# A change to a kernel

A Trainium2 kernel in raw Bass. Each change is traced through the code before it is run; then its result is given, and at the end why.

## The inputs

From the reference program:

~~~python
D_MODEL = 1024
BATCH = 1
SEQ = 512
DEPTH = 2
HEAD_DIM = 64
ROPE_THETA = 10000.0
NORM_EPS = 1e-6
BLOCK = 128
NEG_INF = -1e30
A_Q_HEADS = 8
A_KV_HEADS = 2
A_HALF_WINDOW = 128
B_GROUPS = ((128, 1), (512, 4), (2048, 16))
B_HEADS_PER_GROUP = 4
MOE_GROUPS = 4
EXPERTS_PER_GROUP = 8
N_EXPERTS = MOE_GROUPS * EXPERTS_PER_GROUP
EXPERT_TOP_K = 2
D_EXPERT = 256
MOE_CHUNK = 1024
A_Q_DIM = A_Q_HEADS * HEAD_DIM
A_KV_DIM = A_KV_HEADS * HEAD_DIM
B_DIM = B_HEADS_PER_GROUP * HEAD_DIM
IN_SPLITS = [A_Q_DIM, A_KV_DIM, A_KV_DIM] + [B_DIM] * (3 * len(B_GROUPS)) + [D_MODEL, D_MODEL]
D_IN = sum(IN_SPLITS)
IN_OFFSETS = [int(v) for v in np.cumsum(IN_SPLITS)[:-1]]
kernel_name = 'hybrid_gqa_dilated_hmoe_encoder'
_drawn_inputs = setup_inputs
def setup_inputs(seed: int = 0) -> dict:
    key = jax.random.key(seed)
    ks = jax.random.split(key, 16)
    f32 = jnp.float32
    nrm = lambda k, shape, scale: jax.random.normal(k, shape, f32) * scale
    return {
        'x': jax.random.normal(ks[0], (BATCH, SEQ, D_MODEL), f32),
        'attn_norm_g': 1.0 + nrm(ks[1], (DEPTH, D_MODEL), 0.01),
        'w_in': nrm(ks[2], (DEPTH, D_MODEL, D_IN), D_MODEL ** -0.5),
        'a_sink': nrm(ks[3], (DEPTH, A_Q_HEADS), 0.5),
        'w_branch_a': nrm(ks[4], (DEPTH, A_Q_DIM, D_MODEL), A_Q_DIM ** -0.5),
        'w_branch_b': nrm(ks[5], (DEPTH, B_DIM, D_MODEL), B_DIM ** -0.5),
        'w_out': nrm(ks[6], (DEPTH, D_MODEL, D_MODEL), D_MODEL ** -0.5),
        'ffn_norm_g': 1.0 + nrm(ks[7], (DEPTH, D_MODEL), 0.01),
        'w_router_group': nrm(ks[8], (DEPTH, D_MODEL, MOE_GROUPS), D_MODEL ** -0.5),
        'b_router_group': nrm(ks[9], (DEPTH, MOE_GROUPS), 0.01),
        'w_router_expert': nrm(ks[10], (DEPTH, D_MODEL, N_EXPERTS), D_MODEL ** -0.5),
        'b_router_expert': nrm(ks[11], (DEPTH, N_EXPERTS), 0.01),
        'w_exp_gate': nrm(ks[12], (DEPTH, N_EXPERTS, D_MODEL, D_EXPERT), D_MODEL ** -0.5),
        'w_exp_up': nrm(ks[13], (DEPTH, N_EXPERTS, D_MODEL, D_EXPERT), D_MODEL ** -0.5),
        'w_exp_down': nrm(ks[14], (DEPTH, N_EXPERTS, D_EXPERT, D_MODEL), D_EXPERT ** -0.5),
        'final_norm_g': 1.0 + nrm(ks[15], (D_MODEL,), 0.01),
    }
def setup_inputs(seed=0):
    import zlib
    import numpy as np
    out = dict(_drawn_inputs(seed))
    spreads = {}
    factors = {'attn_norm_g': 3.298,
     'a_sink': 64.0,
     'b_router_expert': 2.694,
     'final_norm_g': 32.805,
     'b_router_group': 6.032}
    for name, (base, spread) in spreads.items():
        noise = np.random.default_rng([zlib.crc32(name.encode()), seed]).standard_normal(out[name].shape)
        drawn = base * np.exp(spread * noise) if base else spread * noise
        out[name] = __import__('jax').numpy.asarray(drawn.astype(out[name].dtype))
    for name, factor in factors.items():
        out[name] = (out[name] * factor).astype(out[name].dtype)
    return out
~~~

## The kernel

This version passes the check below. Parts that the changes do not touch are left out, as marked.

~~~python
import math
from contextlib import ExitStack
import concourse.bass as bass
from concourse import mybir
FP32 = mybir.dt.float32
F32R = mybir.dt.float32r
BF16 = mybir.dt.bfloat16
I32 = mybir.dt.int32
U32 = mybir.dt.uint32
ALU = mybir.AluOpType
ACT = mybir.ActivationFunctionType
AX = mybir.AxisListType
P = 128
T = 512
TT = T // P
D = 1024
KD = D // P
# ... lines 18 to 24 left out
CAP = 64
# ... lines 26 to 37 left out
QKV = [(b, kind, idx) for b, blk in enumerate(BLOCKS) for kind, idx in blk]
NQ = len(QKV)
# ... lines 40 to 46 left out
NSTEP_A, NSTEP_B = 16, 4
STEPS = NSTEP_A + 2 * NSTEP_B
NEEDS = {0: 0, NSTEP_A: 1, NSTEP_A + NSTEP_B: 2}
def attention_order():
    order, turned = [], [0]
    for i in range(BLOCK_AT[1] + 1):
        order.append(("tile", i))
        if i == 1:
            order.append(("turn", 0))
    order += [("scores", 0), ("scores", 1)]
    waiting, nxt = [BLOCK_AT[1]], BLOCK_AT[1] + 1
    order += [("turn", waiting.pop()), ("tile", nxt)]
    if QKV[nxt][1] == V:
        waiting.append(nxt)
    nxt += 1
    def next_tile():
        nonlocal nxt
        last = nxt
        if nxt < NQ:
            order.append(("tile", nxt))
            nxt += 1
        if waiting:
            order.append(("turn", waiting.pop(0)))
        if last < NQ and QKV[last][1] == V:
            waiting.append(last)
    for u in range(NSTEP_A):
        order.append(("transpose", u))
        next_tile()
        order.append(("scores", u + 2))
        order.append(("values", u))
    next_tile()
# ... lines 78 to 83 stand in the diff
            order.append(("values", u - 1))
        if u + 3 < STEPS:
            order.append(("scores", u + 3))
    order.append(("values", STEPS - 1))
    assert nxt == NQ and not waiting
    return order
ORDER = attention_order()
K_ORDER = [6, 7, 0, 1, 2, 3, 4, 5]
OUT_SLOT = [0, 1, 0, 1, 2, 3, 0, 1]
HALVES = [(0, 0), (1, 0), (0, 1), (1, 1), (2, 0), (3, 0), (2, 1), (3, 1)]
# ... lines 94 to 98 left out
MA, MB = 3 * P, T + 2 * P
def hybrid_encoder(nc, x_in, stream, gu_w, dn_w, params, g_rows, consts, masks, out):
    L = stream.shape[0]
    y_rows = nc.dram_tensor("y_rows", (2 * T, D), FP32, kind="Internal").ap()
    h2_rows = nc.dram_tensor("h2_rows", (T, D), FP32, kind="Internal").ap()
# ... lines 104 to 107 left out
    KB = 1024
    base = after(nc.sbuf_base)
    R_X, R_C, R_W, R_H, R_Q, R_S = (base + n * KB for n in (0, 16, 31, 79, 135, 183))
    x = at("x", R_X, [TT, D], FP32)
# ... lines 112 to 130 left out
    gu = [at(f"gu{i}", r, [2, KD, 2 * FE], FP32) for i, r in enumerate((R_W, R_H, R_Q))]
    dn = [at(f"dn{i}", r + 32 * KB, [2, 2, D], FP32) for i, r in enumerate((R_W, R_H, R_Q))]
# ... lines 133 to 144 left out
    prob = [at(f"prob{i}", a, [2, MB], FP32) for i, a in enumerate((R_Q + 30 * KB, R_Q + 36 * KB, R_W + 34 * KB))]
    pt = [at(f"pt{i}", a, [2, MB], FP32) for i, a in enumerate((R_Q + 42 * KB, R_W + 40 * KB))]
# ... lines 147 to 150 left out
    xn = at("xn", R_Q, [TT, D], FP32)
    g_row = at("g_row", R_Q + 40 * KB, [D], FP32)
    yld = at("yld", R_Q, [2, TT, D], FP32)
# ... lines 154 to 167 left out
    mask_f32 = at("mask_f32", R_W, [MA + TT * T + 2 * P], FP32)
# ... lines 169 to 194 left out
    ss, ms, rs = small[:, 0:4], small[:, 4:8], small[:, 8:12]
# ... lines 196 to 204 left out
    with ctx:
# ... lines 206 to 208 left out
        def sems(*names):
            return [sem(n) for n in names]
        cst_ld, par_ld, gr_ld = sems("cst_ld", "par_ld", "gr_ld")
        x_ld = sems(*(f"x_ld{t}" for t in range(TT)))
        raw_ld = sems("raw_ld0", "raw_ld1")
        hi_ok, lo_ok, w_used = sems("hi_ok", "lo_ok", "w_used")
        x_ok, sq_ok, ms_ok, rt_ok, rs_ok, xt_ok = sems("x_ok", "sq_ok", "ms_ok", "rt_ok", "rs_ok", "xt_ok")
        xn_ok = sems(*(f"xn_ok{t}" for t in range(TT)))
        hhi_ok, hlo_ok = sems("hhi_ok", "hlo_ok")
        pj_act, pj_dve, sn_ok, rope_ok, vt_ok, v_ok = sems("pj_act", "pj_dve", "sn_ok", "rope_ok", "vt_ok", "v_ok")
        sw_ld = sems("sw_ld0", "sw_ld1")
        sc_ok, mx_ok, ex_ok, pr_ok, tr_ok = sems("sc_ok", "mx_ok", "ex_ok", "pr_ok", "tr_ok")
        pta_ok, ptd_ok, pv_ok, ohi_ok, olo_ok = sems("pta_ok", "ptd_ok", "pv_ok", "ohi_ok", "olo_ok")
        sig_ok, br_ok, sum_ok, mhi_ok, mlo_ok = sems("sig_ok", "br_ok", "sum_ok", "mhi_ok", "mlo_ok")
        om_ok, xo_ok = sems("om_ok", "xo_ok")
        xtr_ok, xtra_ok, xtrd_ok = sems("xtr_ok", "xtra_ok", "xtrd_ok")
        h2_ok, sqa_ok, rs2_ok = sems("h2_ok", "sqa_ok", "rs2_ok")
        h2_st = sems("h2_st0", "h2_st1")
        lg_ok, rd_ok, ra_ok, rk_ok, rank_ok, cnt_ok, route_ok = sems(
            "lg_ok", "rd_ok", "ra_ok", "rk_ok", "rank_ok", "cnt_ok", "route_ok")
        first_gu, first_dn = sems("first_gu0", "first_gu1"), sems("first_dn0", "first_dn1")
        gu_ld, dn_ld = sems(*(f"gu_ld{i}" for i in range(RING))), sems(*(f"dn_ld{i}" for i in range(RING)))
        gu_part = {p: sems(*(f"gu_part{p}_{q}" for q in range(n))) for p, n in PARTS.items()}
        dn_part = {p: sems(*(f"dn_part{p}_{f}" for f in range(2))) for p in PARTS}
        gu_free = sem("gu_free")
        sel_ok, inf_ok, ix_ok, xgt_ok, xtd_ok = sems("sel_ok", "inf_ok", "ix_ok", "xgt_ok", "xtd_ok")
        xg_ld, ysc = sems("xg_ld0", "xg_ld1"), sems("ysc0", "ysc1")
# ... lines 236 to 242 stand in the diff
        MASK_PARTS = ((ysc[0], 0, MA), (ysc[1], MA, MA + 2 * T), (ov_sc, MA + 2 * T, MA + TT * T + 2 * P))
        def need(eng, s, value):
            eng.wait_ge(s, value + ahead[s])
        held = {e.engine: sem(f"held_{n}") for n, e in
                (("sp", nc.sync), ("act", nc.scalar), ("pe", nc.tensor), ("dve", nc.vector), ("pool", nc.gpsimd))}
        block = ctx.enter_context(nc.Block())
# ... lines 249 to 264 left out
        def _(sp):
            for t in range(TT):
                sp.dma_start(x[:, t, :], x_in[t * P:(t + 1) * P, :]).then_inc(x_ld[t], 16)
            def load_tile(l, i):
                if i >= 2:
                    need(sp, hi_ok, l * NT + i - 1)
                    need(sp, lo_ok, l * NT + i - 1)
                else:
                    need(sp, hi_ok, l * NT)
                    need(sp, lo_ok, l * NT)
                sp.dma_start(raw[:, i % 2, :], stream[bass.ds(l, 1), i, :, :].rearrange("o p n -> p (o n)")).then_inc(raw_ld[i % 2], 16)
            def load_gu(l, p):
                s = p % RING
                sp.dma_start(gu[s][:, :, :, :].rearrange("p e k n -> p e (k n)"),
                             gu_w[bass.ds(l * PAIRS + p, 1), :, :, :].rearrange("o e p n -> p (o e) n")).then_inc(gu_ld[s], 16)
            def load_dn(l, p):
                s = p % RING
                sp.dma_start(dn[s][:, :, :, :].rearrange("p e k n -> p e (k n)"),
                             dn_w[bass.ds(l * PAIRS + p, 1), :, :, :].rearrange("o e p n -> p (o e) n")).then_inc(dn_ld[s], 16)
            def load_gu_part(l, p, q):
                w = KD // PARTS[p]
                sp.dma_start(gu[p % RING][:, :, q * w:(q + 1) * w, :].rearrange("p e k n -> p e (k n)"),
                             gu_w[bass.ds(l * PAIRS + p, 1), :, :, q * w * 2 * FE:(q + 1) * w * 2 * FE].rearrange(
                                 "o e p n -> p (o e) n")).then_inc(gu_part[p][q], 16)
            def load_dn_part(l, p, f):
                sp.dma_start(dn[p % RING][:, :, f, :],
                             dn_w[bass.ds(l * PAIRS + p, 1), :, :, f * D:(f + 1) * D].rearrange("o e p n -> p (o e) n")).then_inc(dn_part[p][f], 16)
            def load_piece(l, p, n):
                if n < 8:
                    e, k = divmod(n, 4)
                    dst, src = gu[p][:, e, 2 * k:2 * k + 2, :].rearrange("p k n -> p (k n)"), gu_w[bass.ds(l * PAIRS + p, 1), e, :, k * D:(k + 1) * D]
                    done = first_gu[p]
                else:
                    e, f = divmod(n - 8, 2)
                    dst, src = dn[p][:, e, f, :], dn_w[bass.ds(l * PAIRS + p, 1), e, :, f * D:(f + 1) * D]
                    done = first_dn[p]
                sp.dma_start(dst, src.rearrange("o p n -> p (o n)")).then_inc(done, 16)
            def swap_halves(l, i):
                if QKV[i][1] == V:
                    return
                r = ROPES[i]
                hold(sp, pj_act, l * NQ + i + 1)
                if r >= 2:
                    sp.wait_ge(rope_ok, l * ROPES[NQ] + r - 1)
                for q in range(4):
# ... lines 310 to 317 stand in the diff
                        need(sp, pv_ok, (l + 1) * STEPS)
                    if NQ + 3 <= i < NQ + 3 + 12:
                        load_piece(l, 0, i - NQ - 3)
                    if i == NQ + NGATE + 2:
                        sp.wait_ge(w_used, l * NT + NQ + NGATE)
                    if NQ + NGATE + 2 <= i < NQ + NGATE + 6:
                        for n in range(3):
                            load_piece(l, 1, 3 * (i - NQ - NGATE - 2) + n)
                for q in range(TT - 1):
                    sp.wait_ge(om_ok, l * (TT - 1) + q + 1)
                    load_gu_part(l, 2, q)
                sp.wait_ge(w_used, (l + 1) * NT)
                load_gu_part(l, 2, TT - 1)
                load_dn_part(l, 2, 0)
                for s in range(2):
                    sp.wait_ge(xg_ld[s], (l * (PAIRS // 2) + 1) * 16)
                load_dn_part(l, 2, 1)
                for q in range(3):
                    sp.wait_ge(gu_free, l * 3 + q + 1)
                    load_gu_part(l, 3, q)
                sp.wait_ge(gu_ok, l * PAIRS + 1)
                load_gu_part(l, 3, 3)
                sp.wait_ge(dn_ok, l * PAIRS + 1)
                load_dn_part(l, 3, 0)
                load_dn_part(l, 3, 1)
                for p in range(4, PAIRS):
                    sp.wait_ge(gu_ok, l * PAIRS + p - RING + 1)
# ... lines 345 to 349 left out
                    sp.wait_ge(dn_ok, l * PAIRS + p - RING + 1)
# ... lines 351 to 355 left out
                def more_experts(r, p, q):
                    sp.wait_ge(dn_ok, (l + 1) * PAIRS)
                    need(sp, ov_sc, q * 16)
                    sp.dma_start(gu[0][:, :, :, :].rearrange("p e k n -> p e (k n)"),
                                 gu_w[bass.ds(l * PAIRS + p, 1), :, :, :].rearrange("o e p n -> p (o e) n")).then_inc(ov_ld, 16)
                    sp.dma_start(dn[0][:, :, :, :].rearrange("p e k n -> p e (k n)"),
                                 dn_w[bass.ds(l * PAIRS + p, 1), :, :, :].rearrange("o e p n -> p (o e) n")).then_inc(ov_ld, 16)
                overflow(sp, l, more_experts)
                total = sp.value_load(rounds_i[0:1, bass.ds(2 * l + 3, 1)], min_val=0, max_val=7 * PAIRS * 2)
                need(sp, ov_sc, total * 16)
                if l + 1 < L:
                    sp.wait_ge(xgt_ok, (l + 1) * PAIRS)
                    sp.wait_ge(inf_ok, (l + 1) * PAIRS)
                    load_tile(l + 1, 0)
                    load_tile(l + 1, 1)
                for s in range(2):
                    need(sp, ysc[s], (l + 1) * (PAIRS // 2) * 16)
# ... lines 373 to 382 stand in the diff
        @block.tensor
        def _(pe):
            mm = nc.tensor.matmul
            def three(dst, a, b, start, stop):
                (ah, al), (bh, bl) = a, b
                mm(dst, ah, bh, start=start, stop=False)
                mm(dst, ah, bl, start=False, stop=False)
                return mm(dst, al, bh, start=False, stop=stop)
            def wt(i, k, n=P, s=None):
                s = i % 2 if s is None else s
# ... lines 393 to 400 left out
            pe.sem_inc(pv_ok, ahead[pv_ok])
            pe.wait_ge(cst_ld, 16)
            for l in range(L):
# ... lines 404 to 406 left out
                for t in range(TT):
                    pe.wait_ge(xn_ok[t], l + 1)
                    for k in range(KD):
                        last = nc.tensor.transpose(bank[k][:, t * P:(t + 1) * P], xn[:, t, k * P:(k + 1) * P], ident)
                    last.then_inc(xt_ok, 1)
                def qkv_tile(i, l=l):
# ... lines 413 to 416 left out
                    if i == 0:
                        for n, k in enumerate(K_ORDER):
# ... lines 419 to 423 left out
                def transpose_v(i, l=l):
# ... lines 425 to 429 left out
                    if before:
                        pe.wait_ge(ptd_ok, l * STEPS + len(before))
# ... lines 432 to 434 left out
                def scores(u, l=l):
                    if u < NSTEP_A and u % TT == 0:
                        pe.wait_ge(rope_ok, l * ROPES[NQ] + 2 + u // TT)
                    elif u in NEEDS:
                        end = BLOCK_AT[NEEDS[u]] + len(BLOCKS[NEEDS[u]])
                        pe.wait_ge(rope_ok, l * ROPES[NQ] + ROPES[end])
                    need(pe, mx_ok, l * STEPS + max(0, u - 1 if u < NSTEP_A else u))
                    for h in range(2):
                        rows = slice(h * DH, (h + 1) * DH)
                        if u < NSTEP_A:
# ... lines 445 to 448 left out
                    if u >= NSTEP_A:
# ... lines 450 to 452 left out
                        for h in range(2):
                            rows = slice(h * DH, (h + 1) * DH)
                            mm(bank[2 * h][:, :], qk[rows, 0, cols], qk[rows, 1, :], start=True, stop=True)
                        for g in (1, 2):
                            for h in range(2):
                                rows = slice(h * DH, (h + 1) * DH)
# ... lines 459 to 461 left out
                def transposes(u, l=l):
                    pe.wait_ge(pr_ok, l * STEPS + u + 1)
                    s = u % 3
                    if u > NSTEP_A:
                        pe.wait_ge(pta_ok, l * STEPS + u)
                        pe.wait_ge(ptd_ok, l * STEPS + u)
                    if u == NSTEP_A:
                        pe.wait_ge(pj_act, (l + 1) * NQ)
                    if u < NSTEP_A:
                        t = u % TT
                        n = min(TT, t + 2) - max(0, t - 1)
                        for h in range(2):
                            if h:
                                turned = sum(1 for what, i in ORDER[:ORDER.index(("transpose", u))] if what == "turn")
# ... lines 476 to 487 left out
                def values(u, l=l):
                    pe.wait_ge(pta_ok, l * STEPS + u + 1)
                    pe.wait_ge(ptd_ok, l * STEPS + u + 1)
# ... lines 491 to 498 left out
                    cols = slice(t * P, (t + 1) * P)
                    if u < NSTEP_A:
# ... lines 501 to 506 left out
                    for n, (v, c0) in enumerate(terms):
                        for h in range(2):
                            last = mm(bank[7][h * DH:(h + 1) * DH, cols], v(h), pt[u % 2][:, h, c0:c0 + P],
                                      start=n == 0, stop=n == len(terms) - 1)
                    last.then_inc(pv_ok, 1)
                def first_gate(g, l=l):
                    if g == 0:
                        need(pe, mx_ok, (l + 1) * STEPS)
                    need(pe, lo_ok, l * NT + NQ + g + 1)
                    project(bank[g][:, :], NQ + g).then_inc(w_used, 1)
# ... lines 517 to 523 stand in the diff
                    need(pe, br_ok, l * KD + it * 2 + half)
                    for gte in range(2):
                        need(pe, lo_ok, l * NT + it * 6 + i0 + gte + 1)
                        project(bank[b4 + gte][:, :], i0 + gte).then_inc(w_used, 1)
                def branch(it, half, l=l):
                    b4, i0 = 4 * half, NQ + 3 * half
                    need(pe, lo_ok, l * NT + it * 6 + i0 + 3)
# ... lines 531 to 558 left out
                def turn_x(n, l=l):
                    t, half = HALVES[n]
                    pe.wait_ge(xo_ok, l * 2 * TT + half * TT + t + 1)
                    if n >= 3:
                        pe.wait_ge(xtra_ok, l * NH + n - 2)
                    for j in range(4):
                        k = 4 * half + j
# ... lines 566 to 568 left out
                def router_logits(n, l=l):
                    t, half = HALVES[n]
# ... lines 571 to 577 left out
                    for j in range(4):
                        last = mm(bank[3 + t // 2][:, (t % 2) * NLOG:(t % 2 + 1) * NLOG], xtr[:, n % 2, j, :], wr[:, 4 * half + j, :],
# ... lines 580 to 648 left out
                def landed(first, later, n):
                    if n < 2:
                        pe.wait_ge(first[n], (l + 1) * (8 if first is first_gu else 4) * 16)
# ... lines 652 to 677 left out
                def down_pair(n):
# ... lines 679 to 682 left out
                    if n in PARTS:
                        for f in range(2):
                            pe.wait_ge(dn_part[n][f], (l + 1) * 16)
                            for half in range(2):
                                last = down_step(n % RING, half, f)
# ... lines 688 to 722 left out
        def _(act):
            run = nc.scalar.activation
            act.dma_start(cst[:, :], consts).then_inc(cst_ld, 16)
            act.sem_inc(hi_ok, ahead[hi_ok])
            act.sem_inc(sig_ok, ahead[sig_ok] + 2)
            def split_hi(l, i, it=0):
                act.wait_ge(raw_ld[i % 2], (l * (NT // 2) + it * 3 + i // 2 + 1) * 16)
                if i >= 2:
                    act.wait_ge(w_used, l * NT + it * 6 + i - 1)
                run(w_hi[i % 2][:, :], raw[:, i % 2, :], ACT.Copy).then_inc(hi_ok, 1)
            def split_out_hi(l, n):
                i, s = NQ + NGATE + n, OUT_SLOT[n]
                act.wait_ge(raw_ld[i % 2], (l * (NT // 2) + i // 2 + 1) * 16)
# ... lines 736 to 740 left out
            def square(t, l):
                act.wait_ge(x_ok, l * TT + t + 1)
                run(xn[:, t, :], x[:, t, :], ACT.Square, accum_out=ss[:, t:t + 1]).then_inc(sq_ok, 1)
            def root(t, n):
                act.wait_ge(ms_ok, n + 1)
                run(rs[:, t:t + 1], ms[:, t:t + 1], ACT.Sqrt).then_inc(rt_ok, 1)
            def scale_x(t, l):
                act.wait_ge(rs_ok, l * (TT - 1) + t + 1)
                run(xn[:, t, :], x[:, t, :], ACT.Identity, scale=rs[:, t:t + 1]).then_inc(xn_ok[t], 1)
# ... lines 750 to 760 stand in the diff
                root(TT - 1, 2 * l * TT + TT - 1)
                if l == 0:
                    split_hi(l, 0)
                scale_x(TT - 2, l)
                if l == 0:
                    split_hi(l, 1)
                act.wait_ge(par_ld, (l + 1) * 16)
# ... lines 768 to 770 left out
                def epilogue(i, l=l):
                    _b, kind, idx = QKV[i]
                    act.wait_ge(w_used, l * NT + i + 1)
                    src = bank[tile_bank(i)]
                    if kind == V:
                        n = VS[i]
                        if n >= 2:
                            act.wait_ge(vt_ok, l * VS[NQ] + n - 1)
                        if _b and idx:
                            run(in_order(vt[:, n % 2, :]), by_residue(src[:, :]), ACT.Copy).then_inc(pj_act, 1)
                        else:
                            run(vt[:, n % 2, :], src[:, :], ACT.Copy).then_inc(pj_act, 1)
                        return
                    r = ROPES[i]
                    if r >= 2:
                        act.wait_ge(pj_dve, l * ROPES[NQ] + r - 1)
                        act.wait_ge(sw_ld[r % 2], (l * SWAPS[r % 2] + r // 2) * 64)
                    run(pj[:, r % 2, :], src[:, :], ACT.Copy).then_inc(pj_act, 1)
                def width(u):
                    t = u % TT
                    return (min(TT, t + 2) - max(0, t - 1)) * P if u < NSTEP_A else MB
                def exps(u, l=l):
                    need(act, mx_ok, l * STEPS + u + 1)
                    s = u % 2
                    if u < NSTEP_A:
                        run(es[:, 2 * s:2 * s + 2], nm2[:, 2 * s:2 * s + 2], ACT.Exp)
                    for h in range(2):
                        p = prob[u % 3][:, h, 0:width(u)]
                        last = run(p, p, ACT.Exp, bias=nmx[:, 2 * s + h:2 * s + h + 1], scale=-1.0,
                                   accum_out=rsum[:, 2 * s + h:2 * s + h + 1])
                    last.then_inc(ex_ok, 1)
                def copy_pt(u, l=l):
                    act.wait_ge(tr_ok, l * STEPS + u + 1)
                    need(act, pv_ok, l * STEPS + max(0, u - 1))
                    if u < NSTEP_A:
                        run(pt[u % 2][:, 0, 0:width(u)], bank[4][:, 0:width(u)], ACT.Copy).then_inc(pta_ok, 1)
                    else:
                        run(pt[u % 2][:, 0, 0:T], bank[4][:, :], ACT.Copy)
                        run(pt[u % 2][:, :, T:MB], bank[6][:, :].rearrange("p (h n) -> p h n", h=2), ACT.Copy).then_inc(pta_ok, 1)
                def copy_o(pair, l=l):
                    need(act, pv_ok, l * STEPS + 4 * pair + 4)
                    if pair < 4:
# ... lines 813 to 831 stand in the diff
                        for gte in range(2):
                            act.wait_ge(w_used, l * NT + it * 6 + i0 + gte + 1)
                            if gte == 0:
                                need(act, br_ok, l * KD + it * 2 + half)
                            run(sg[:, half, gte, :], bank[4 * half + gte][:, :], ACT.Sigmoid).then_inc(sig_ok, 1)
                        split_hi(l, i0 + 3, it)
                        split_hi(l, i0 + 4, it)
                        act.wait_ge(sum_ok, l * KD + it * 2 + half + 1)
                        run(m_hi[:, :, bass.ds(it * 2 + half, 1), :].rearrange("p t o n -> p t (o n)"),
                            mab[:, half, 0, :].rearrange("p (t n) -> p t n", n=P), ACT.Copy).then_inc(mhi_ok, 1)
                        split_hi(l, i0 + 5, it)
                for n in range(3, NOUT):
                    split_out_hi(l, n)
                load_table()
# ... lines 846 to 859 left out
                def square_b(t, l=l):
# ... lines 861 to 863 left out
                    run(xn2[t % 2][:, T:D], x[:, t, T:D], ACT.Square, accum_out=ss[:, t:t + 1]).then_inc(sq_ok, 1)
                def h2_tile(t, l=l):
                    act.wait_ge(rs2_ok, l * TT + t + 1)
                    run(xn2[t % 2][:, :], x[:, t, :], ACT.Identity, scale=rs[:, t:t + 1]).then_inc(h2_ok, 1)
# ... lines 868 to 904 left out
                    run(sil[:, :], bank[0][:, 0:FE], ACT.Silu).then_inc(ov_sil, 1)
                overflow(act, l, more_experts)
                if l + 1 < L:
                    split_hi(l + 1, 0)
                    split_hi(l + 1, 1)
                load_table()
# ... lines 911 to 917 stand in the diff
            tt, ts, stt = v.tensor_tensor, v.tensor_scalar, v.scalar_tensor_tensor
            def masks_in():
                for s, _a, _b in MASK_PARTS:
                    dve.wait_ge(s, ahead[s])
# ... lines 922 to 927 stand in the diff
            ts(info[:, :, :, 1], c(C_TOK, TT).rearrange("p (t o) -> p t o", o=1).to_broadcast([P, TT, NE]), 0.0, None, ALU.add)
            for s in (lo_ok, mx_ok):
                dve.sem_inc(s, ahead[s])
            dve.sem_inc(br_ok, ahead[br_ok] + 1)
            v.drain()
            def split_lo(l, i, it=0):
                need(dve, hi_ok, l * NT + it * 6 + i + 1)
                tt(w_lo[i % 2][:, :], raw[:, i % 2, :], w_hi[i % 2][:, :].bitcast(FP32), ALU.subtract).then_inc(lo_ok, 1)
            def mean(t, n):
                one = slice(t, t + 1)
                dve.wait_ge(sq_ok, n + 1)
                ts(ms[:, one], ss[:, one], 1.0 / D, EPS, ALU.mult, ALU.add).then_inc(ms_ok, 1)
            def rstd(one, n):
                dve.wait_ge(rt_ok, n + 1)
                v.reciprocal(nt1[:, one], rs[:, one])
                v.drain()
                for t in range(one.start, one.stop):
                    t = slice(t, t + 1)
                    stt(nt2[:, t], nt1[:, t], nt1[:, t], ms[:, t], ALU.mult, ALU.mult)
                v.drain()
                ts(nt2[:, one], nt2[:, one], -0.5, 1.5, ALU.mult, ALU.add)
                v.drain()
                return tt(rs[:, one], nt1[:, one], nt2[:, one], ALU.mult)
            def split_out_lo(l, n):
                i, s = NQ + NGATE + n, OUT_SLOT[n]
                need(dve, hi_ok, l * NT + i + 1)
                tt(w_lo[s][:, :], raw[:, i % 2, :], w_hi[s][:, :].bitcast(FP32), ALU.subtract).then_inc(lo_ok, 1)
            def scale_x(t):
                ts(xn[:, t, :], x[:, t, :], rs[:, t:t + 1], None, ALU.mult).then_inc(xn_ok[t], 1)
            def last_two(l):
                n = 2 * l * TT
                rstd(slice(TT - 2, TT - 1), n + TT - 2).then_inc(rs_ok, 1)
                scale_x(1)
                mean(TT - 1, n + TT - 1)
                rstd(slice(TT - 1, TT), n + TT - 1)
                v.drain()
                scale_x(TT - 1)
            for t in range(TT):
                dve.wait_ge(x_ld[t], 16)
                dve.sem_inc(x_ok, 1)
                if 0 < t:
# ... lines 969 to 976 stand in the diff
                    split_lo(l, 0)
                    split_lo(l, 1)
                for n, k in enumerate(K_ORDER):
# ... lines 980 to 985 stand in the diff
                        return
                    r = ROPES[i]
                    dve.wait_ge(pj_act, l * NQ + i + 1)
                    if r >= 2:
                        dve.wait_ge(rope_ok, l * ROPES[NQ] + r - 1)
                    tt(rca[:, r % 2, :], pj[:, r % 2, :], c(C_COS, T), ALU.mult).then_inc(pj_dve, 1)
# ... lines 992 to 997 left out
                def maxima(u, l=l):
                    hold(dve, sc_ok, l * STEPS + u + 1)
                    s = u % 2
                    for h in range(2):
                        m = nmx[:, 2 * s + h:2 * s + h + 1]
                        if u < NSTEP_A:
# ... lines 1004 to 1009 left out
                        else:
                            r = (u - NSTEP_A) % TT
# ... lines 1012 to 1016 left out
                    v.drain()
                    two = slice(2 * s, 2 * s + 2)
                    if u < NSTEP_A:
                        tt(nm2[:, two], nmx[:, two], sink[:, 2 * j:2 * j + 2], ALU.add).then_inc(mx_ok, 1)
                    else:
                        tt(nmx[:, two], nmx[:, two], nm2[:, two], ALU.min).then_inc(mx_ok, 1)
                def normalise(u, l=l):
                    dve.wait_ge(ex_ok, l * STEPS + u + 1)
                    s = u % 2
                    two = slice(2 * s, 2 * s + 2)
                    if u < NSTEP_A:
                        t = u % TT
                        n = (min(TT, t + 2) - max(0, t - 1)) * P
                        tt(den[:, two], rsum[:, two], es[:, two], ALU.add)
                        v.drain()
# ... lines 1032 to 1035 left out
                    v.drain()
                    for h in range(2):
                        p = prob[u % 3][:, h, 0:n]
                        last = ts(p, p, den[:, 2 * s + h:2 * s + h + 1], None, ALU.mult)
                    last.then_inc(pr_ok, 1)
                def copy_pt(u, l=l):
                    dve.wait_ge(tr_ok, l * STEPS + u + 1)
                    need(dve, pv_ok, l * STEPS + max(0, u - 1))
                    t = u % TT
                    n = (min(TT, t + 2) - max(0, t - 1)) * P if u < NSTEP_A else T
                    v.tensor_copy(pt[u % 2][:, 1, 0:n], bank[5][:, 0:n]).then_inc(ptd_ok, 1)
                def copy_o(pair, l=l):
                    dve.wait_ge(ohi_ok, l * 6 + pair + 1)
                    hi, lo, src = o_hi[:, pair, :].bitcast(FP32), o_lo[:, pair, :], bank[7][:, :]
                    if pair >= 4:
                        hi, lo, src = by_residue(hi), by_residue(lo), in_order(src)
                    tt(lo, src, hi, ALU.subtract).then_inc(olo_ok, 1)
                dve.wait_ge(par_ld, (l + 1) * 16)
                ts(nsink[:, :], sink, -1.0, None, ALU.mult)
# ... lines 1055 to 1069 stand in the diff
                            normalise(i + 1)
                    elif what == "gate":
                        split_lo(l, NQ + 1 + i)
                    elif i % TT == TT - 1:
                        copy_o(i // TT)
                with dve.Fori(0, KD // 2) as it:
                    for half in range(2):
                        i0 = NQ + 3 * half
                        split_lo(l, i0 + 3, it)
                        need(dve, sig_ok, l * 2 * KD + it * 4 + 2 * half + 4)
                        dve.wait_ge(w_used, l * NT + it * 6 + i0 + 3)
                        need(dve, mlo_ok, l * KD + it * 2 + half)
                        tt(mab[:, half, 0, :], bank[4 * half + 2][:, :], sg[:, half, 0, :], ALU.mult)
                        tt(mab[:, half, 1, :], bank[4 * half + 3][:, :], sg[:, half, 1, :], ALU.mult).then_inc(br_ok, 1)
                        split_lo(l, i0 + 4, it)
                        split_lo(l, i0 + 5, it)
                for n in range(3, NOUT - 1):
                    split_out_lo(l, n)
                def add_out(dh, t, l=l):
                    half = slice(dh * T, (dh + 1) * T)
                    tt(x[:, t, half], x[:, t, half], bank[4 * dh + t][:, :], ALU.add).then_inc(xo_ok, 1)
# ... lines 1091 to 1096 left out
                def norm_tile(t, l=l):
                    n = (2 * l + 1) * TT + t
                    one = slice(t, t + 1)
                    dve.wait_ge(sq_ok, n + 1)
                    stt(ms[:, one], ss[:, one], 1.0 / D, ms_a[:, one], ALU.mult, ALU.add).then_inc(ms_ok, 1)
                def scale_tile(t, l=l):
                    rstd(slice(t, t + 1), (2 * l + 1) * TT + t).then_inc(rs2_ok, 1)
                def rows(ap):
                    return ap.rearrange("p (o n) -> p o n", o=1)
                def choose_group(g, l=l):
                    two = slice(2 * g, 2 * g + 2)
                    logit = bank[3 + g]
                    for j in range(2):
                        stt(elg[:, j, 0:NLOG], logit[:, j * NLOG:(j + 1) * NLOG], rs[:, 2 * g + j:2 * g + j + 1], br, ALU.mult, ALU.add)
                    v.drain()
                    for j in range(2):
                        v.max(top_g[:, j, :], elg[:, j, NE:NE + 8])
                    v.drain()
                    for j in range(2):
                        v.max_index(idx_g[:, j, :].bitcast(U32), top_g[:, j, :], elg[:, j, NE:NE + 8])
                    last = tt(ge[:, two, :], elg[:, :, NE:NLOG], top_g[:, :, 0:1].to_broadcast([P, 2, NGRP]), ALU.subtract)
                    if g:
                        last.then_inc(rd_ok, 1)
                    v.drain()
                    v.tensor_copy(idxf[:, :, 0:1], idx_g[:, :, 0:1].bitcast(U32))
                    v.drain()
                    tt(other, rows(c(C_IOTA, NGRP)).to_broadcast([P, 2, NGRP]), idxf[:, :, 0:1].to_broadcast([P, 2, NGRP]), ALU.not_equal)
                    v.drain()
                    for j in range(2):
                        by_group = elg[:, j, 0:NE].rearrange("p (g e) -> p g e", e=EPG)
                        stt(by_group, other[:, j, :].rearrange("p (g o) -> p g o", o=1).to_broadcast([P, NGRP, EPG]), -3.0e38, by_group,
                            ALU.mult, ALU.add)
                    v.drain()
                    for j in range(2):
                        v.max(top_e[:, j, :], elg[:, j, 0:NE])
                    v.drain()
# ... lines 1133 to 1137 left out
                    v.drain()
                    v.tensor_copy(idxf[:, :, 1:3], idx_e[:, :, 0:2].bitcast(U32))
                    v.drain()
# ... lines 1141 to 1143 left out
                    v.drain()
                    tt(asg[:, two, :], oh12[:, :, 0, :], oh12[:, :, 1, :], ALU.add).then_inc(rk_ok, 1)
                    stt(info[:, two, :, 0], oh12[:, :, 1, :], float(T),
                        c(C_TOK + 2 * g, 2).rearrange("p (t o) -> p t o", o=1).to_broadcast([P, 2, NE]), ALU.mult, ALU.add)
                    v.drain()
                    ts(rankm[:, two, :], asg[:, two, :], -NEVER, NEVER, ALU.mult, ALU.add)
                def rank_group(g, l=l):
                    two = slice(2 * g, 2 * g + 2)
                    v.drain()
# ... lines 1153 to 1155 left out
                    v.drain()
                dve.wait_ge(sqa_ok, l + 1)
                ts(ms_a, ss_a, 1.0 / D, EPS, ALU.mult, ALU.add)
                v.drain()
# ... lines 1160 to 1165 left out
                v.drain()
# ... lines 1167 to 1181 left out
                def slots(n, done):
                    for e in range(2):
                        half = slice(e * CAP, (e + 1) * CAP)
                        last = ts(slot[half, n, :], bank[7][half, 2 * e:2 * e + 2], float(2 * T), None, ALU.add)
                    last.then_inc(done, 1)
                def turned(s, done):
                    for kh in range(2):
                        k4 = slice(4 * kh, 4 * kh + 4)
                        tt(xgt[:, s, k4, :], bank[2 + kh][:, :].rearrange("p (k n) -> p k n", k=4),
                           g2_col[:, k4].rearrange("p (k o) -> p k o", o=1).to_broadcast([P, 4, P]), ALU.mult).then_inc(done, 1)
                def y_half(n):
                    dve.wait_ge(dn_ok, n0 + n + 1)
                    need(dve, ysc[n % 2], (l * (PAIRS // 2) + n // 2) * 16)
                    v.tensor_copy(yb[n % 2][:, T:D], bank[5][:, :]).then_inc(yd_ok, 1)
# ... lines 1196 to 1204 left out
                v.drain()
# ... lines 1206 to 1217 left out
                v.drain()
                ts(more[:, 0:7], c(C_THR, 7), cnt_s[:, 0:1], None, ALU.is_lt)
                v.drain()
                v.tensor_reduce(rounds_f[:, 0:1], more[:, 0:7], AX.X, ALU.add)
                v.drain()
                v.tensor_copy(rounds_i[0:1, bass.ds(2 * l, 2)], rounds_f[0:1, :])
                v.drain()
                stt(rounds_f[:, 1:2], rounds_f[:, 0:1], float(PAIRS), rounds_f[:, 1:2], ALU.mult, ALU.add)
                v.drain()
# ... lines 1227 to 1230 left out
                v.drain()
                v.reciprocal(wts[:, :, 1:2], wts[:, :, 0:1])
                v.reciprocal(wts[:, :, 5:6], wts[:, :, 4:5])
                v.drain()
                tt(wts[:, :, 6:7], wts[:, :, 1:2], wts[:, :, 5:6], ALU.mult)
                v.drain()
                tt(wts[:, :, 7:8], wts[:, :, 6:7], wts[:, :, 3:4], ALU.mult)
                dve.wait_ge(xgt_ok, n0 + 1)
                turned(0, xtd_ok)
                for n in range(PAIRS):
# ... lines 1241 to 1243 left out
                    tt(z[:, :], bank[n % 2][:, FE:2 * FE], sil[:, :], ALU.mult).then_inc(z_ok, 1)
# ... lines 1245 to 1251 left out
                def more_experts(r, p, q):
                    with dve.If(p == 0):
                        ts(rankm, rankm, -float(CAP), None, ALU.add)
                        v.drain()
# ... lines 1256 to 1265 left out
                    tt(z[:, :], bank[0][:, FE:2 * FE], sil[:, :], ALU.mult).then_inc(ov_z, 1)
# ... lines 1267 to 1270 left out
                    v.tensor_copy(yb[0][:, T:D], bank[5][:, :]).then_inc(ov_y, 1)
                overflow(dve, l, more_experts)
                if l + 1 < L:
                    for i in range(2):
                        need(dve, ysc[i], (l + 1) * (PAIRS // 2) * 16)
                        split_lo(l + 1, i)
                n = (2 * l + 2) * TT
                for t in range(TT):
                    dve.wait_ge(yl_ld[0][t], (l + 1) * 16)
                    stt(x[:, t, :], yld[:, 0, t, :], wts[:, t, 6:7], x[:, t, :], ALU.mult, ALU.add)
                    if t:
                        mean(t - 1, n + t - 1)
                    v.drain()
                    dve.wait_ge(yl_ld[1][t], (l + 1) * 16)
# ... lines 1285 to 1307 stand in the diff
                    r = ROPES[i]
                    pool.wait_ge(sw_ld[r % 2], (l * SWAPS[r % 2] + r // 2 + 1) * 64)
                    g.tensor_tensor(swp[:, r % 2, :], swp[:, r % 2, :], c(C_SIN, T), ALU.mult).then_inc(sn_ok, 1)
                    pool.wait_ge(sn_ok, l * ROPES[NQ] + r + 1)
                    pool.wait_ge(pj_dve, l * ROPES[NQ] + r + 1)
                    if b == 0:
                        g.tensor_tensor(qk_a[:, idx, :], rca[:, r % 2, :], swp[:, r % 2, :], ALU.add).then_inc(rope_ok, 1)
                    elif idx == 1:
# ... lines 1316 to 1319 left out
                with pool.Fori(0, KD // 2) as it:
                    for half in range(2):
                        n = l * KD + it * 2 + half
                        need(pool, br_ok, n + 2)
                        g.tensor_tensor(mab[:, half, 0, :], mab[:, half, 0, :], mab[:, half, 1, :], ALU.add).then_inc(sum_ok, 1)
                        pool.wait_ge(mhi_ok, n + 1)
                        one = bass.ds(it * 2 + half, 1)
                        g.tensor_tensor(m_lo[:, :, one, :].rearrange("p t o n -> p t (o n)"),
                                        mab[:, half, 0, :].rearrange("p (t n) -> p t n", n=P),
# ... lines 1329 to 1363 left out
            pool.wait_ge(x_ok, L * TT + 1)
            pool.dma_start(g_row[:, :], g_rows).then_inc(gr_ld, 16)
# ... lines 1366 to 1389 left out
def lay_out(np, w):
    w_in, L = w["w_in"], w["w_in"].shape[0]
# ... lines 1392 to 1430 left out
    order = [h for j in range(4) for h in (j, j + 4)]
# ... lines 1432 to 1436 left out
def kernel(**inputs):
# ... lines 1438 to 1444 left out
    args = [nc.dram_tensor(f"in_{n}", arrays[n].shape, FP32, kind="ExternalInput").ap() for n in names]
    args.append(nc.dram_tensor("out_x", (T, D), FP32, kind="ExternalOutput").ap())
# ... lines 1447 to 1449 left out
~~~

## The check

Each version is built for the chip and then run in the instruction-level simulator with its race detector on. The run must end, and the outputs must be finite and agree with the reference within bounds. A version can fail by a data race, a semaphore race, a deadlock, NaN or inf, wrong values, a read of memory that it has not written, or a refusal by the build. The simulator fills memory that was never written with NaN and refuses most reads of bytes that still belong to an earlier tile.

## Change 1, to the kernel above

~~~diff
--- before.py
+++ after.py
@@ -78,6 +78,8 @@
     order.append(("scores", NSTEP_A + 2))
     for u in range(NSTEP_A, STEPS):
         order.append(("transpose", u))
+        if u == STEPS - 3:
+            order.append(("split", NQ))
         if u >= STEPS - 2:
             order.append(("gate", u - STEPS + 2))
         if u > NSTEP_A:
@@ -236,7 +238,7 @@
         gu_ok, sil_ok, z_ok, zt_ok, zte_ok, dn_ok, ya_ok, yd_ok = sems(
             "gu_ok", "sil_ok", "z_ok", "zt_ok", "zte_ok", "dn_ok", "ya_ok", "yd_ok")
         yl_ld = [sems(*(f"yl_ld{k}_{t}" for t in range(TT))) for k in range(2)]
-        fin_ok, out_st = sems("fin_ok", "out_st")
+        warm_ok, fin_ok, out_st = sems("warm_ok", "fin_ok", "out_st")
         ov_ld, ov_sel, ov_inf, ov_ix, ov_ga, ov_xt, ov_xe, ov_gu, ov_sil, ov_z, ov_zt, ov_ze, ov_dn, ov_y, ov_sc = sems(
             *("ov_" + n for n in ("ld", "sel", "inf", "ix", "ga", "xt", "xe", "gu", "sil", "z", "zt", "ze", "dn", "y", "sc")))
         ahead = {hi_ok: 1, lo_ok: 1, sig_ok: 1, br_ok: 1, mlo_ok: 1, pv_ok: 1, mx_ok: 1, ysc[0]: 16, ysc[1]: 16, ov_sc: 16}
@@ -310,8 +312,11 @@
                     sp.dma_start(swp[q * 32:q * 32 + 32, r % 2, :], pj[(q ^ 1) * 32:(q ^ 1) * 32 + 32, r % 2, :]).then_inc(sw_ld[r % 2], 16)
             for l in range(L):
                 for i in range(NT):
-                    if 4 <= i < NQ + 4:
+                    if 4 <= i < NQ + 2:
                         swap_halves(l, i - 4)
+                    if i == NQ + 2:
+                        swap_halves(l, NQ - 2)
+                        swap_halves(l, NQ - 1)
                     if i >= 2 or l == 0:
                         load_tile(l, i)
                     if i == NQ + 3:
@@ -373,10 +378,10 @@
                 for t in range(TT):
                     for k in range(2):
                         sp.dma_start(yld[:, k, t, :], y_rows[k * T + t * P:k * T + (t + 1) * P, :]).then_inc(yl_ld[k][t], 16)
-            for t in range(TT):
-                sp.wait_ge(fin_ok, t + 1)
-                sp.dma_start(out[t * P:(t + 1) * P, :], yld[:, 1, t, :]).then_inc(out_st, 16)
-            sp.wait_ge(out_st, TT * 16)
+            for n, (t, half) in enumerate(((0, slice(0, D)), (1, slice(0, D)), (2, slice(0, D)), (3, slice(0, T)), (3, slice(T, D)))):
+                sp.wait_ge(fin_ok, n + 1)
+                sp.dma_start(out[t * P:(t + 1) * P, half], yld[:, 1, t, half]).then_inc(out_st, 16)
+            sp.wait_ge(out_st, 5 * 16)
         def tile_bank(i):
             return 6 + i % 2 if i < BLOCK_AT[1] else 6
         BANK_BEFORE = {i: max(j for j in range(i) if tile_bank(j) == tile_bank(i)) for i in range(2, NQ)}
@@ -517,7 +522,8 @@
                 act_on = {"tile": qkv_tile, "turn": transpose_v, "scores": scores, "transpose": transposes, "values": values,
                           "gate": first_gate}
                 for what, i in ORDER:
-                    act_on[what](i)
+                    if what in act_on:
+                        act_on[what](i)
                 def gates(it, half, l=l):
                     b4, i0 = 4 * (half % 2), NQ + 3 * half
                     need(pe, sig_ok, l * 2 * KD + it * 4 + 2 * half)
@@ -750,11 +756,13 @@
             def norm(l):
                 for t in range(TT - 1):
                     square(t, l)
-                    if t == TT - 2:
+                    if t == TT - 2 and l < L:
                         scale_x(0, l)
                     root(t, 2 * l * TT + t)
             def load_table():
                 run(spare, ms[:, 0:1], ACT.Sqrt)
+            act.wait_ge(warm_ok, 1)
+            load_table()
             norm(0)
             for l in range(L):
                 square(TT - 1, l)
@@ -813,19 +821,31 @@
                         run(o_hi[:, pair, :], bank[7][:, :], ACT.Copy).then_inc(ohi_ok, 1)
                     else:
                         run(by_residue(o_hi[:, pair, :]), in_order(bank[7][:, :]), ACT.Copy).then_inc(ohi_ok, 1)
+                late = None
                 for what, i in ORDER:
                     if what == "tile":
-                        if i:
+                        if 0 < i < NQ - 1:
                             split_hi(l, i + 1)
                         epilogue(i)
                     elif what == "scores":
-                        exps(i)
+                        if i < NSTEP_A + 2:
+                            exps(i)
+                        else:
+                            late = i
                     elif what == "transpose":
                         copy_pt(i)
+                        if late is not None and i != NSTEP_A + TT:
+                            exps(late)
+                            late = None
+                    elif what == "split":
+                        split_hi(l, i)
                     elif what == "gate":
                         split_hi(l, NQ + 1 + i)
                     elif what == "values" and i % TT == TT - 1:
                         copy_o(i // TT)
+                        if i == NSTEP_A + TT - 1:
+                            exps(late)
+                            late = None
                 with act.Fori(0, KD // 2) as it:
                     for half in range(2):
                         i0 = NQ + 3 * half
@@ -911,7 +931,6 @@
                 norm(l + 1)
             square(TT - 1, L)
             root(TT - 1, 2 * L * TT + TT - 1)
-            scale_x(TT - 2, L)
         @block.vector
         def _(dve):
             v = nc.vector
@@ -922,6 +941,7 @@
                 v.tensor_copy(mask_a[:, :], mask_f32[:, 0:MA])
                 v.tensor_copy(mask_b[:, :, :], mask_f32[:, MA:MA + TT * T].rearrange("p (r n) -> p r n", n=T))
                 v.tensor_copy(mask_b12[:, :], mask_f32[:, MA + TT * T:MA + TT * T + 2 * P])
+            v.memset(ms[:, 0:1], 1.0).then_inc(warm_ok, 1)
             dve.wait_ge(cst_ld, 16)
             v.memset(rounds_i[0:1, :], 0)
             v.memset(rounds_f[:, :], 0.0)
@@ -969,8 +989,6 @@
                     mean(t - 1, t - 1)
                 if t == 2:
                     rstd(slice(0, 2), 1).then_inc(rs_ok, 2)
-            masks_in()
-            v.drain()
             for l in range(L):
                 last_two(l)
                 if l == 0:
@@ -980,6 +998,9 @@
                     dve.wait_ge(hhi_ok, l * KD + n + 1)
                     stt(h_lo[:, k, :], bank[k][:, :], g_col[:, k:k + 1], h_hi[:, k, :].bitcast(FP32), ALU.mult,
                         ALU.subtract).then_inc(hlo_ok, 1)
+                if l == 0:
+                    masks_in()
+                    v.drain()
                 def epilogue(i, l=l):
                     b, kind, idx = QKV[i]
                     if kind == V:
@@ -1055,15 +1076,20 @@
                 tt(wr, wr, g2_col.rearrange("p (k o) -> p k o", o=1).to_broadcast([P, KD, NLOG]), ALU.mult)
                 for what, i in ORDER:
                     if what == "tile":
-                        if i:
+                        if 0 < i < NQ - 1:
                             split_lo(l, i + 1)
-                        epilogue(i)
+                        if i < NQ - 1:
+                            epilogue(i)
                     elif what == "turn":
                         copy_v(i)
                     elif what == "scores":
                         maxima(i)
                         if i == 1:
                             normalise(0)
+                        if i == NSTEP_A + 1:
+                            epilogue(NQ - 1)
+                    elif what == "split":
+                        split_lo(l, i)
                     elif what == "transpose":
                         copy_pt(i)
                         if i + 1 < STEPS:
@@ -1285,23 +1311,31 @@
                     stt(x[:, t, :], yld[:, 1, t, :], wts[:, t, 7:8], x[:, t, :], ALU.mult, ALU.add).then_inc(x_ok, 1)
                     if t == 2:
                         rstd(slice(0, 2), n + 1).then_inc(rs_ok, 2)
-            def final(t):
-                dve.wait_ge(xn_ok[t], L + 1)
-                tt(yld[:, 1, t, :], xn[:, t, :], g_row[:, :], ALU.mult).then_inc(fin_ok, 1)
+            def final(t, half):
+                return stt(yld[:, 1, t, half], x[:, t, half], rs[:, t:t + 1], g_row[:, half], ALU.mult, ALU.mult)
+            n, row = 2 * L * TT, slice(0, D)
+            rstd(slice(2, 3), n + 2)
             dve.wait_ge(gr_ld, 16)
-            last_two(L)
-            for t in range(TT):
-                final(t)
+            v.drain()
+            final(0, row).then_inc(fin_ok, 1)
+            mean(TT - 1, n + TT - 1)
+            final(1, row).then_inc(fin_ok, 1)
+            rstd(slice(TT - 1, TT), n + TT - 1)
+            v.drain()
+            final(2, row).then_inc(fin_ok, 1)
+            for half in range(2):
+                final(TT - 1, slice(half * T, (half + 1) * T)).then_inc(fin_ok, 1)
         @block.gpsimd
         def _(pool):
             g = nc.gpsimd
-            pool.wait_ge(x_ld[0], 16)
-            for s, a, b in MASK_PARTS:
-                pool.dma_start(mask_f32[:, a:b], masks[:, a:b]).then_inc(s, ahead[s])
             pool.sem_inc(mlo_ok, ahead[mlo_ok] + 1)
             for l in range(L):
                 pool.wait_ge(x_ok, l * TT + 1)
                 pool.dma_start(par[:, :], params[bass.ds(l, 1), :, :].rearrange("o p n -> p (o n)")).then_inc(par_ld, 16)
+                if l == 0:
+                    pool.wait_ge(raw_ld[0], 16)
+                    for s, a, b in MASK_PARTS:
+                        pool.dma_start(mask_f32[:, a:b], masks[:, a:b]).then_inc(s, ahead[s])
                 for i, (b, kind, idx) in enumerate(QKV):
                     if kind == V:
                         continue
~~~

### Trace

1. Hunks in order:
 - `attention_order` adds `("split", NQ)` at u == STEPS - 3.
 - `warm_ok` is a new semaphore.
 - SP swaps tiles NQ-2 and NQ-1 together at i == NQ+2 (`swp`, `pj`, `sw_ld`).
 - SP stores the output in five pieces (`fin_ok`, `out_st`).
 - PE skips unknown order names.
 - ACT drops `scale_x` for l == L and gains an early `load_table`.
 - ACT delays `exps` for u >= 18 through `late`, and moves `split_hi(NQ)`.
 - DVE adds a memset of `ms[:, 0:1]` and moves `masks_in` behind the first `h_lo` loop.
 - DVE moves `split_lo(NQ)` and `epilogue(NQ - 1)`.
 - `final` becomes one `stt` from `x`, `rs` and `g_row`.
 - Pool issues the mask DMAs after `par` and `raw_ld[0]`.

2. Order, with STEPS = 16 + 8 = 24. The split lands at u = 21 after transpose 21, and the gates at u = 22 and 23. PE ignores it; ACT and DVE each have a branch. The printed `ORDER.index(("transpose", u))` use has u < 16, in front of the insertion, so its count is unchanged.

3. Split counts. Does each tile get split once and in order? Tiles 0 and 1 come before the order, tile step i in 1..NQ-2 splits i+1 (up to NQ-1), "split" takes NQ, the gates take NQ+1 and NQ+2, and the Fori continues with `i0 + 3` = NQ+3. Nothing is skipped. `split_hi(NQ)` waits `w_used` NQ-1, long met. `first_gate(0)` needs `lo_ok` NQ+1, supplied at u = 21, ahead of u = 22.

4. SP deadlock? `load_tile(NQ+1)` needs `hi_ok` NQ, given at tile NQ-2. Then i = NQ+2 holds on `pj_act` NQ-1 and NQ, the latter given by ACT's `epilogue(NQ-1)`, which needs tile NQ-1 only; `rope_ok` r-1 comes from tiles before it. Only then does `load_tile(NQ+2)` wait for `hi_ok` NQ+1, from the split. `split_hi(NQ)` reads a tile loaded two trips earlier. ACT's wait on `sw_ld` in `epilogue(NQ-1)` concerns rope r-2, at most tile NQ-3, swapped at i = NQ+1. No cycle.

5. DVE `epilogue(NQ-1)` after `maxima(17)`. Could PE need its rope for scores 17? NEEDS lists 0, 16 and 20 only, plus A rows below 16. Scores 20 stands at u = 17, behind scores 17, so `pj_dve` and Pool's `rope_ok` arrive. `maxima(17)` waits for PE scores 17, which needs `mx_ok` 17 from `maxima(16)`. If the last tile is a V, `epilogue` returns at once.

6. Late exps by hand: scores 18 sets late; copy_pt(16) then exps(18); copy_pt(17) then exps(19); copy_pt(18), exps(20); copy_pt(19), exps(21). At transpose 20 the test `i != NSTEP_A + TT` skips, values 19 runs `copy_o(4)` and then exps(22). Scores 23 sets late; copy_pt(21), exps(23). All run once, and `late` ends None.
 DVE `normalise(i + 1)` at transpose i needs exps(i+1): normalise(21) at 20 has exps(21), and normalise(22) at 21 has exps(22). `copy_o(4)` waits for PE values 19, which follows transposes(20), needing `pr_ok` 21 only. No loop.

7. Can a later maxima overwrite what a delayed exps still reads? `maxima(u+3)` writes `nmx` slot (u+3)%2, last read by exps(u+1); DVE has just run normalise(u+1), which waits `ex_ok` u+2. Prob slot (u+3)%3 was read by transposes(u), covered by copy_pt(u)'s `tr_ok`. For `rsum`, exps(u) waits `mx_ok` u+1, behind normalise(u-2). All three closed.

8. Early table load. `v.memset(ms[:, 0:1], 1.0).then_inc(warm_ok, 1)` writes what `load_table` reads. Does mean(0) overwrite it too soon? It waits `sq_ok` 1, from ACT's square(0), issued behind `load_table`; the Trainium skill calls ScalarE strict FIFO. The initialised column also rules out NaN there.

9. Masks on Pool: the wait on `raw_ld[0]` is met by SP's tile 0; tile 2's load waits on `hi_ok`, so the early value has one source. DVE waits `ysc` and `ov_sc` at 16 as before. `g_col` in the `h_lo` loop is covered by `hhi_ok`, since ACT waits `par_ld` beforehand.

10. What can now touch `mask_f32` (R_W, 2688 floats, 10752 bytes) while it is live? Formerly ACT's split_hi(0,0) followed `masks_in` through `ms_ok`; now it need not. SP fills gu[0] and dn[0], all 48 KiB of R_W, from i = NQ+3 after only `pv_ok`, while `w_hi`, `w_lo`, `h_hi` and `h_lo` still serve the gates, so those are not in R_W.
 Attention buffers remain. Pool's `qk_a` and PE scores follow `pj_dve`, behind `masks_in`. ACT's first writes of `vt` and `pj` follow only `w_used`, and PE's tile 0 needs `hlo_ok`, issued in front of `masks_in`. A race exists if one of ACT's writes lies in the first 10752 bytes of R_W; their addresses are left out. This stays open.
 The mask copies are ordered before their users by the drain and by `pj_dve`.

11. Final. n = 2·L·TT. The loop has done means 0..2 and rstd(0:2). ACT's norm(L) gives roots 0..2 with no `scale_x`; `rstd(slice(2, 3), n + 2)` waits `rt_ok` n+3, root 2. A drain stands between that and final(0). mean(3) waits `sq_ok` n+4, root 3 follows, and rstd(3:4) waits `rt_ok` n+4, then a drain before any read of `rs[3]`. The result x·rs·g equals the old product.
 Square writes `xn`, which is `yld[:, 0]`; final writes `yld[:, 1]`, already consumed by the same engine and drained. `stt` operands are `[P, n]` SBUF tensors with a `[P, 1]` scalar, legal.

12. Stores: five `fin_ok` increments (0, 1, 2, 3a, 3b) match the waits 1..5, and 5·16 = 80 closes `out_st`. The half rows are disjoint from DVE's next write. The removed `xn_ok` waits served a buffer no longer read.

13. Weighing: every counted wait balances and no cycle appears. The riskiest access is ACT's first `vt`/`pj` write against `masks_in`; no printed line places it in `mask_f32`. The riskiest printed one, the delayed `exps`, is closed by `dve.wait_ge(ex_ok, ...)` in `normalise`. The forecast is a pass, with a data race over `mask_f32` as the remaining danger.

Verdict before the run: it passes the check (chance of passing: 77 in 100).

### Result

The version passed the check. It also gave the right result on a Trainium2 chip.

## Why change 1 passed

A near version deadlocked:

~~~text
DeadlockException: Deadlock detected!
simulate(): machine quiescent with 6 timeline(s) still parked — deadlock:
  Core 0: PL waits for SP, SP waits for ACT, ACT waits for PE, PE waits for PL.
  The program has branches, so an instruction said to be still to come may never run.
  Core 0: PL is stuck at I-10705 (TensorTensor, kernel.py:1341): sw_ld0 (Sem130) is 512 and must be >= 576. SP I-317 (DMACopy, kernel.py:312) would add 16, but comes 3 instructions after I-312, where SP is stuck; 39 more instructions would add to it.
[cut]
~~~

From that version to this one:

~~~diff
--- before.py
+++ after.py
@@ -313,6 +313,9 @@
             for l in range(L):
                 for i in range(NT):
-                    if 4 <= i < NQ + 4:
+                    if 4 <= i < NQ + 2:
                         swap_halves(l, i - 4)
+                    if i == NQ + 2:
+                        swap_halves(l, NQ - 2)
+                        swap_halves(l, NQ - 1)
                     if i >= 2 or l == 0:
                         load_tile(l, i)
~~~

The place most likely to break is SP's trip `i == NQ + 2`. There `load_tile(l, NQ + 2)` needs `hi_ok` l·NT + NQ + 1 (plus its head start), so it waits for the split of tile NQ. The change moves that split to `("split", NQ)` at u = 21.

ACT reaches it only after PE's earlier transposes, and PE's scores 20 (in the order at u = 17) waits for `rope_ok` through the last block. For the last rotated tile, Pool needs `sw_ld` from that tile's swap. `swap_halves(l, NQ - 1)` ahead of `load_tile` keeps this free of a cycle: the swap waits only for `pj_act` and earlier `rope_ok`.

The near version kept `4 <= i < NQ + 4`, which put this swap at trip NQ+3, behind the blocked load. Its message gives that ring: Pool at `sw_ld0` 512 of 576, eight swaps of 64 where nine are needed, waits for SP, SP for ACT, ACT for PE, PE for Pool. That SP stands in `load_tile(NQ + 2)` is likely; the message names only I-312.

In the passing kernel before the change, ACT's tile step ran `split_hi(l, i + 1)` up to i = NQ-1, so the split of NQ came early. The rule, from code and message: SP issues in order, so a load waiting on a late split must not precede a swap that split depends on.

The trace in hindsight. Step 4 decided it: it puts both final swaps ahead of `load_tile(NQ+2)`'s wait for the split, and step 5 adds that scores 20 gets its `rope_ok`. Step 6 is false in "needing `pr_ok` 21 only": `transposes` with u = 20 > 16 also waits `pta_ok` and `ptd_ok` l·STEPS + 20. Both come from copy_pt(19), ahead of the delayed exps(22), so no loop follows. Step 4's "needs tile NQ-1 only" is also too narrow: for a rotated tile with r >= 2, ACT's `epilogue` waits `pj_dve` r-1 as well, which DVE gives at an earlier tile, so that adds no cycle. Step 13 named the delayed `exps` as the riskiest printed access; the near run failed by the order of a swap behind a load's wait, which is no access. Step 10 rested on left-out addresses and on PE's left-out `hlo_ok` wait; the pass settles its `mask_f32` doubt only for the simulator's race detector, and the chip run gave the right result.

To carry over. When a split that frees a load buffer is moved later, list what the load's in-order queue still has to issue behind that load, and check that nothing the split depends on is among it.
